# A change to a kernel

A Trainium2 kernel in Tile. Each change is traced through the code before it is run; then its result is given, and at the end why.

## The inputs

From the reference program:

~~~python
D_MODEL = 1024
BATCH = 1
SEQ = 1024
DEPTH = 2
HEAD_DIM = 64
D_MIX = D_MODEL
HA = (D_MIX // 2) // (2 * HEAD_DIM)
HB = (D_MIX // 4) // HEAD_DIM
HC = (D_MIX // 4) // HEAD_DIM
WA = HA * 2 * HEAD_DIM
WB = HB * HEAD_DIM
WC = HC * HEAD_DIM
ROT_DIM = HEAD_DIM // 4
ROPE_THETA = 500000.0
Q_BLOCK = 128
LN_EPS = 1e-5
SUBLN_EPS = 1e-5
DEEPNORM_ALPHA = (2 * DEPTH) ** 0.25
DEEPNORM_BETA = (8 * DEPTH) ** -0.25
SPLIT_SIZES = (WA, WA, WA, WA, WB, WB, WB, HB, WB, WC, WC, WC, WC)
VALUE_SEGMENTS = (2, 6, 11)
D_IN = sum(SPLIT_SIZES)
SPLIT_POINTS = tuple(int(v) for v in np.cumsum(SPLIT_SIZES)[:-1])
kernel_name = 'hybrid_diff_fox_stickbreak_heads'
_drawn_inputs = setup_inputs
def setup_inputs(seed: int = 0) -> dict:
    key = jax.random.key(seed)
    ks = jax.random.split(key, 13)
    x = jax.random.normal(ks[0], (BATCH, SEQ, D_MODEL), jnp.float32)
    ln_in_g = 1.0 + 0.02 * jax.random.normal(ks[1], (D_MODEL,), jnp.float32)
    ln_in_b = 0.02 * jax.random.normal(ks[2], (D_MODEL,), jnp.float32)
    col_scale = jnp.concatenate([
        jnp.full((n,), DEEPNORM_BETA if i in VALUE_SEGMENTS else 1.0, jnp.float32)
        for i, n in enumerate(SPLIT_SIZES)])
    w_in = (jax.random.normal(ks[3], (DEPTH, D_MODEL, D_IN), jnp.float32)
            * (D_MODEL ** -0.5) * col_scale)
    b_forget = 1.0 + 0.1 * jax.random.normal(ks[4], (DEPTH, HB), jnp.float32)
    lambda_q1 = 0.1 * jax.random.normal(ks[5], (DEPTH, HEAD_DIM), jnp.float32)
    lambda_k1 = 0.1 * jax.random.normal(ks[6], (DEPTH, HEAD_DIM), jnp.float32)
    lambda_q2 = 0.1 * jax.random.normal(ks[7], (DEPTH, HEAD_DIM), jnp.float32)
    lambda_k2 = 0.1 * jax.random.normal(ks[8], (DEPTH, HEAD_DIM), jnp.float32)
    subln_g = 1.0 + 0.02 * jax.random.normal(ks[9], (DEPTH, 2 * HEAD_DIM), jnp.float32)
    w_out = (jax.random.normal(ks[10], (DEPTH, D_MIX, D_MODEL), jnp.float32)
             * (D_MIX ** -0.5) * DEEPNORM_BETA)
    ln_g = 1.0 + 0.02 * jax.random.normal(ks[11], (DEPTH, D_MODEL), jnp.float32)
    ln_b = 0.02 * jax.random.normal(ks[12], (DEPTH, D_MODEL), jnp.float32)
    return {'x': x, 'ln_in_g': ln_in_g, 'ln_in_b': ln_in_b, 'w_in': w_in,
            'b_forget': b_forget, 'lambda_q1': lambda_q1, 'lambda_k1': lambda_k1,
            'lambda_q2': lambda_q2, 'lambda_k2': lambda_k2, 'subln_g': subln_g,
            'w_out': w_out, 'ln_g': ln_g, 'ln_b': ln_b}
def setup_inputs(seed=0):
    import zlib
    import numpy as np
    out = dict(_drawn_inputs(seed))
    spreads = {}
    factors = {'b_forget': 64.0,
     'lambda_q1': 5.308,
     'lambda_q2': 3.882,
     'lambda_k2': 5.603,
     'subln_g': 8.0}
    for name, (base, spread) in spreads.items():
        noise = np.random.default_rng([zlib.crc32(name.encode()), seed]).standard_normal(out[name].shape)
        drawn = base * np.exp(spread * noise) if base else spread * noise
        out[name] = __import__('jax').numpy.asarray(drawn.astype(out[name].dtype))
    for name, factor in factors.items():
        out[name] = (out[name] * factor).astype(out[name].dtype)
    return out
~~~

## The kernel

This version passes the check below.

~~~python
import math
from contextlib import ExitStack
import concourse.bass as bass
import concourse.tile as tile
from concourse import mybir
from concourse._compat import with_exitstack
F32 = mybir.dt.float32
F32R = mybir.dt.float32r
AF = mybir.ActivationFunctionType
ALU = mybir.AluOpType
PSUM = bass.MemoryType.PSUM
DRAM = bass.MemoryType.DRAM
P = 128
D = 1024
S = 1024
NB = S // P
NK = D // P
DEPTH = 2
HALF = 512
EPS = 1e-5
ALPHA = (2 * DEPTH) ** 0.25
QSCALE = 0.125
AQ, AK, AV, AG = 0, 512, 1024, 1536
BQ, BK, BV, BF, BG = 2048, 2304, 2560, 2816, 2820
CQ, CK, CV, CG = 3076, 3332, 3588, 3844
def f32(ap):
    return ap.bitcast(F32)
def row_pieces(n):
    cut = {640: 384, 768: 384, 896: 512, 1024: 512}.get(n, n)
    return [(0, cut)] + ([(cut, n)] if cut < n else [])
SCORE_US = [2 * sum(0.0945 if b - a == P else (b - a) / 2370 for a, b in row_pieces((i + 1) * P)) for i in range(NB)]
LAG = (0, 1, 2, 4)
@with_exitstack
def tile_trunk(ctx, tc, x, ln_in_g, ln_in_b, w_in, b_forget, lambda_q1, lambda_k1, lambda_q2,
               lambda_k2, subln_g, w_out, ln_g, ln_b, c_ident, c_mask, c_tri, c_rope, out):
    nc = tc.nc
    const = ctx.enter_context(tc.tile_pool(name="const", bufs=1))
    sb = ctx.enter_context(tc.tile_pool(name="sb", bufs=1))
    tiny = ctx.enter_context(tc.tile_pool(name="tiny", bufs=3))
    ps = ctx.enter_context(tc.tile_pool(name="ps", bufs=1, space=PSUM))
    dr = ctx.enter_context(tc.tile_pool(name="dr", bufs=1, space=DRAM))
    bufs = {"hT": 4, "K": 4, "Q1": 8, "Q2": 4, "e": 4, "wT": 2, "v": 2, "praw": 2, "y": 2, "gate": 1,
            "ou": 2, "wraw": 3, "whi": 5, "wlo": 5, "xy": 1, "yp": 1, "cs": 1}
    pbufs = {"acc": 2, "S": 4, "T": 2}
    def big(tag, name, shape=(P, S), dt=F32):
        return sb.tile(list(shape), dt, tag=tag, name=name, bufs=bufs[tag])
    def bank(tag, name, shape=(P, HALF)):
        return ps.tile(list(shape), F32, tag=tag, name=name, bufs=pbufs[tag])
    ident = const.tile([P, P], F32, name="ident")
    mask = const.tile([P, D + P], F32, name="mask")
    mhalf = const.tile([P, 4], F32, name="mhalf")
    h_dram = [dr.tile([S, D], F32, name=f"h_dram{l}") for l in range(DEPTH)]
    y_dram = [dr.tile([D, S], F32, name=f"y_dram{l}") for l in range(DEPTH)]
    c_dram = [dr.tile([NB * 4, P], F32, name=f"c_dram{l}") for l in range(DEPTH)]
    def load_gb(g_row, b_row, key):
        gt, bt = big("praw", f"lng_{key}"), big("praw", f"lnb_{key}")
        nc.sync.dma_start(gt, g_row.partition_broadcast(P))
        nc.sync.dma_start(bt, b_row.partition_broadcast(P))
        return gt, bt
    def norm_block(r, gt, bt, key, on_act=False):
        mv = tiny.tile([P, 2], F32, tag="mv", name=f"mv_{key}")
        if on_act:
            junk = big("Q1", f"junk_{key}", (P, HALF))
            sm = tiny.tile([P, 4], F32, tag="sm", name=f"sm_{key}")
            for a in range(2):
                nc.scalar.activation(junk, r[:, a * HALF:(a + 1) * HALF], AF.Copy, accum_out=sm[:, a:a + 1])
            nc.vector.tensor_scalar(mv[:, 0:1], sm[:, 0:1], sm[:, 1:2], 1.0 / D, ALU.add, ALU.mult)
            nc.vector.tensor_scalar(mv[:, 1:2], mv[:, 0:1], -1.0, None, ALU.mult)
            for a in range(2):
                nc.scalar.activation(junk, r[:, a * HALF:(a + 1) * HALF], AF.Square, bias=mv[:, 1:2],
                                     accum_out=sm[:, 2 + a:3 + a])
            nc.vector.tensor_tensor(mv[:, 1:2], sm[:, 2:3], sm[:, 3:4], ALU.add)
            nc.vector.tensor_scalar(mv[:, 1:2], mv[:, 1:2], 1.0 / D, None, ALU.mult)
        else:
            st = tiny.tile([P, 2, 6], F32, tag="st", name=f"st_{key}")
            for a in range(2):
                nc.vector.bn_stats(st[:, a, :], r[:, a * HALF:(a + 1) * HALF])
            nc.vector.bn_aggr(mv, st)
        rs = tiny.tile([P, 1], F32, tag="rs", name=f"rs_{key}")
        nc.gpsimd.tensor_scalar(rs, mv[:, 1:2], EPS, None, ALU.add)
        nc.gpsimd.tensor_tensor(rs, rs, mhalf[:, 0:1], ALU.pow)
        nc.vector.scalar_tensor_tensor(r, r, mv[:, 0:1], gt, ALU.subtract, ALU.mult)
        nc.vector.scalar_tensor_tensor(r, r, rs, bt, ALU.mult, ALU.add)
        return r
    def new_ht(key):
        return [[big("hT", f"hT_{key}_{a}_{b}", (P, NK, HALF), F32R) for b in range(2)] for a in range(2)]
    def spread(h, blk, hts, key):
        half, c = divmod(blk, 4)
        hi, lo = hts[half]
        cols = slice(c * P, (c + 1) * P)
        for n in range(2):
            t = bank("T", f"ht_ps_{key}_{n}")
            for k in range(4):
                m = (4 * n + k) * P
                nc.tensor.transpose(out=t[:, k * P:(k + 1) * P], in_=h[:, m:m + P], identity=ident)
            t3 = t.rearrange("p (k s) -> p k s", k=4)
            hs = hi[:, 4 * n:4 * n + 4, cols]
            nc.scalar.copy(hs, t3)
            nc.vector.tensor_tensor(lo[:, 4 * n:4 * n + 4, cols], t3, f32(hs), ALU.subtract)
    def split_w(raw, shape, key, lo_engine=None):
        hi, lo = big("whi", f"whi_{key}", shape, F32R), big("wlo", f"wlo_{key}", shape, F32R)
        nc.scalar.copy(hi, raw)
        (lo_engine or nc.gpsimd).tensor_tensor(lo, raw, f32(hi), ALU.subtract)
        return hi, lo
    def load_w(layer, col, n, key, lo_engine=None):
        kn = 4 if n == P else 2
        res = []
        for k in range(0, NK, kn):
            raw = big("wraw", f"wr_{key}_{k}", (P, kn, n))
            src = w_in[layer, k * P:(k + kn) * P, col:col + n].rearrange("(k p) c -> p k c", p=P)
            nc.sync.dma_start(raw, src)
            hi, lo = split_w(raw, (P, kn, n), f"{key}_{k}", lo_engine)
            res += [(hi[:, j, :], lo[:, j, :]) for j in range(kn)]
        return res
    def proj_cols(hts, w, evac, key):
        for half in range(2):
            hhi, hlo = hts[half]
            acc = bank("acc", f"acc_{key}_{half}")
            for k in range(NK):
                whi, wlo = w[k]
                nc.tensor.matmul(acc, lhsT=whi, rhs=hhi[:, k, :], start=k == 0, stop=False)
                nc.tensor.matmul(acc, lhsT=whi, rhs=hlo[:, k, :], start=False, stop=False)
                nc.tensor.matmul(acc, lhsT=wlo, rhs=hhi[:, k, :], start=False, stop=k == NK - 1)
                yield 0.65
            evac(half, acc)
    def proj_rows(hts, ws, n, evac, key):
        for blk in range(NB):
            hhi, hlo = hts[blk // 4]
            c = slice((blk % 4) * P, (blk % 4 + 1) * P)
            acc = bank("acc", f"acr_{key}_{blk}")
            for k in range(NK):
                whi, wlo = ws[k]
                nc.tensor.matmul(acc[:, :n], lhsT=hhi[:, k, c], rhs=whi, start=k == 0, stop=False)
                nc.tensor.matmul(acc[:, :n], lhsT=hhi[:, k, c], rhs=wlo, start=False, stop=False)
                nc.tensor.matmul(acc[:, :n], lhsT=hlo[:, k, c], rhs=whi, start=False, stop=k == NK - 1)
                yield 0.33
            evac(blk, acc)
    def split_rows(src, dst, cols, scale):
        for s in range(2):
            a, b = slice(64 * s, 64 * s + 64), slice(64 - 64 * s, 128 - 64 * s)
            hi = dst[s][a, cols]
            nc.scalar.activation(hi, src[a], AF.Copy, scale=scale)
            if scale == 1.0:
                nc.vector.tensor_tensor(dst[s][b, cols], src[a], f32(hi), ALU.subtract)
            else:
                nc.vector.scalar_tensor_tensor(dst[s][b, cols], src[a], scale, f32(hi), ALU.mult, ALU.subtract)
    def swapped(q1, key, halves):
        res = [[None, None], [None, None]]
        for half in halves:
            for s in range(2):
                q2 = big("Q2", f"Q2_{key}_{s}_{half}", (P, HALF), F32R)
                nc.sync.dma_start(f32(q2)[0:64], f32(q1[s][half])[64:128])
                nc.sync.dma_start(f32(q2)[64:128], f32(q1[s][half])[0:64])
                res[s][half] = q2
        return res
    def proj_gate(layer, hts, col, y, key):
        w = load_w(layer, col, P, f"g{key}")
        def evac(half, acc):
            cs = slice(half * HALF, (half + 1) * HALF)
            g = big("gate", f"gate_{key}_{half}", (P, HALF))
            nc.scalar.activation(g, acc, AF.Silu)
            nc.vector.tensor_tensor(y[:, cs], y[:, cs], g, ALU.mult)
        yield from proj_cols(hts, w, evac, f"g{key}")
    def proj_v(layer, hts, col, n, key, fx=None, ws=None):
        v = big("v", f"v_{key}", (P, NB, 256))
        ws = ws or load_w(layer, col, n, f"v{key}")
        def evac(blk, acc):
            nc.vector.tensor_copy(v[:, blk, :], acc[:, :256])
            if fx is not None:
                x_t, bias = fx
                nc.vector.tensor_tensor(x_t[:, blk * 4:blk * 4 + 4], acc[:, 256:260], bias, ALU.add)
        yield from proj_rows(hts, ws, n, evac, f"v{key}")
        return v
    def proj_heads(layer, hts, col, is_q, key, rope=None):
        scale = QSCALE if is_q else 1.0
        res = [[None, None], [None, None]] if is_q else [None, None]
        raw = big("praw", f"praw_{key}") if rope is not None else None
        def dest(half):
            if is_q:
                for s in range(2):
                    res[s][half] = big("Q1", f"Q1_{key}_{s}_{half}", (P, HALF), F32R)
                return [res[s][half] for s in range(2)], slice(0, HALF)
            if half == 0:
                for s in range(2):
                    res[s] = big("K", f"K_{key}_{s}", (P, S), F32R)
            return res, slice(half * HALF, (half + 1) * HALF)
        def evac(half, acc):
            if rope is None:
                d, cs = dest(half)
                split_rows(acc, d, cs, scale)
                return
            hs = slice(half * HALF, (half + 1) * HALF)
            nc.scalar.activation(raw[:, hs], acc, AF.Copy, scale=scale)
            xy, yp = big("xy", f"xy_{key}_{half}", (64, HALF)), big("yp", f"yp_{key}_{half}", (32, HALF))
            for s in range(2):
                r0 = 64 * s
                nc.sync.dma_start(xy[16 * s:16 * s + 16], raw[r0:r0 + 16, hs])
                nc.sync.dma_start(xy[32 + 16 * s:32 + 16 * s + 8], raw[r0 + 8:r0 + 16, hs])
                nc.sync.dma_start(xy[32 + 16 * s + 8:32 + 16 * s + 16], raw[r0:r0 + 8, hs])
            nc.gpsimd.tensor_tensor(xy, xy, rope[:, hs], ALU.mult)
            nc.sync.dma_start(yp, xy[32:64])
            nc.gpsimd.tensor_tensor(xy[0:32], xy[0:32], yp, ALU.add)
            for s in range(2):
                nc.sync.dma_start(raw[64 * s:64 * s + 16, hs], xy[16 * s:16 * s + 16])
            d, cs = dest(half)
            split_rows(raw[:, hs], d, cs, 1.0)
        yield from proj_cols(hts, load_w(layer, col, P, key), evac, key)
        return res
    def scores(i, kst, q1, q2, key):
        half, rows = i // 4, slice((i % 4) * P, (i % 4 + 1) * P)
        res = []
        for a, b in row_pieces((i + 1) * P):
            sc = bank("S", f"S_{key}_{a}")
            nc.tensor.matmul(sc[:, :b - a], lhsT=q1[half][:, rows], rhs=kst[:, a:b], start=True, stop=False)
            nc.tensor.matmul(sc[:, :b - a], lhsT=q2[half][:, rows], rhs=kst[:, a:b], start=False, stop=True)
            res.append((a, b, sc[:, :b - a]))
        return res
    def neg_max(pieces, other, e, key):
        lowest = 3.0e38
        for a, b, sc in pieces:
            nm = tiny.tile([P, 1], F32, tag="nm", name=f"nm_{key}_{a}", bufs=6)
            nc.vector.tensor_tensor_reduce(e[:, a:b], sc, other[:, a:b], -1.0, lowest, ALU.add, ALU.min, nm)
            lowest = nm
        return lowest
    def transposed(w, i, key):
        n = (i + 1) * P
        wt = big("wT", f"wT_{key}")
        for a in range(0, n, HALF):
            m = min(HALF, n - a)
            t = bank("T", f"T_{key}_{a}")
            for c in range(0, m, P):
                nc.tensor.transpose(out=t[:, c:c + P], in_=w[:, a + c:a + c + P], identity=ident)
            if a == 0:
                nc.scalar.copy(wt[:, a:a + m], t[:, :m])
            else:
                nc.vector.tensor_copy(wt[:, a:a + m], t[:, :m])
        return wt
    def attn_a(layer, head, kst, q1, q2, v, vcol, y, nlam, sg):
        key = f"A{layer}{head}"
        z1 = tiny.tile([P, NB], F32, tag="z1", name=f"z1_{key}", bufs=2)
        ws, wts, ous = {}, {}, {}
        def soft(i):
            n = (i + 1) * P
            es = []
            for s in range(2):
                k2 = f"{key}_{i}_{s}"
                sc = scores(i, kst[s], q1[s], q2[s], k2)
                e = big("e", f"e_{k2}")
                nm = neg_max(sc, mask[:, D + P - n:], e, k2)
                z = z1[:, i:i + 1] if s == 0 else tiny.tile([P, 1], F32, tag="z2", name=f"z2_{k2}")
                nc.scalar.activation(e[:, :n], e[:, :n], AF.Exp, bias=nm, scale=-1.0, accum_out=z)
                es.append(e)
            c = tiny.tile([P, 1], F32, tag="c", name=f"c_{key}_{i}")
            nc.vector.reciprocal(c, z)
            nc.vector.scalar_tensor_tensor(c, c, nlam, z1[:, i:i + 1], ALU.mult, ALU.mult)
            nc.vector.scalar_tensor_tensor(es[0][:, :n], es[1][:, :n], c, es[0][:, :n], ALU.mult, ALU.add)
            ws[i] = es[0]
            return 2 * SCORE_US[i]
        def turn(i):
            wts[i] = transposed(ws.pop(i), i, f"{key}_{i}")
            return 0.11 * (i + 1)
        def mix(i):
            wt = wts.pop(i)
            o = bank("T", f"O_{key}_{i}")
            for j in range(i + 1):
                nc.tensor.matmul(o[:, :P], lhsT=wt[:, j * P:(j + 1) * P], rhs=v[:, j, vcol:vcol + P],
                                 start=j == 0, stop=j == i)
            if i % 4 == 0:
                ous[i // 4] = big("ou", f"ou_{key}_{i}", (P, 4, P))
            nc.vector.tensor_copy(ous[i // 4][:, i % 4, :], o[:, :P])
            return 0.22 * (i + 1)
        def close(i):
            if i % 4 != 3:
                return 0.0
            ou, cs = ous.pop(i // 4), slice(i - 3, i + 1)
            t = bank("T", f"To_{key}_{i}")
            ss = tiny.tile([P, 4], F32, tag="ss", name=f"ss_{key}_{i}", bufs=2)
            rs = tiny.tile([P, 4], F32, tag="rsa", name=f"rsa_{key}_{i}", bufs=2)
            for b in range(4):
                nc.scalar.activation(t[:, b * P:(b + 1) * P], ou[:, b, :], AF.Square, scale=P ** -0.5,
                                     accum_out=ss[:, b:b + 1])
            nc.vector.scalar_tensor_tensor(rs, z1[:, cs], EPS, z1[:, cs], ALU.mult, ALU.mult)
            nc.vector.tensor_tensor(rs, rs, ss, ALU.add)
            nc.gpsimd.tensor_tensor(rs, rs, mhalf, ALU.pow)
            for b in range(4):
                nc.vector.tensor_scalar(ou[:, b, :], ou[:, b, :], rs[:, b:b + 1], None, ALU.mult)
                nc.tensor.transpose(out=t[:, b * P:(b + 1) * P], in_=ou[:, b, :], identity=ident)
            nc.vector.tensor_scalar(y[:, (i - 3) * P:(i + 1) * P], t, sg, None, ALU.mult)
            return 0.44
        return [(i, soft, turn, mix, close) for i in range(NB)]
    def attn_pair(layer, kind, pair, kst, q1, q2, v, y, negc=None):
        key = f"{kind}{layer}{pair}"
        ws, wts = {}, {}
        def soft(i):
            n = (i + 1) * P
            for s in range(2):
                k2 = f"{key}_{i}_{s}"
                sc = scores(i, kst[s], q1[s], q2[s], k2)
                if kind == "B":
                    diag = negc[s][:, n - P:n]
                    nc.gpsimd.tensor_tensor(diag, diag, mask[:, D:], ALU.add)
                    w = big("e", f"e_{k2}")
                    nm = neg_max(sc, negc[s], w, k2)
                    z = tiny.tile([P, 1], F32, tag="z2", name=f"z2_{k2}")
                    nc.scalar.activation(w[:, :n], w[:, :n], AF.Exp, bias=nm, scale=-1.0, accum_out=z)
                    nc.vector.reciprocal(z, z)
                    nc.vector.tensor_scalar(w[:, :n], w[:, :n], z, None, ALU.mult)
                else:
                    f, w = big("e", f"f_{k2}"), big("e", f"s_{k2}")
                    for a, b, p in sc:
                        nc.scalar.activation(f[:, a:b], p, AF.Sigmoid, scale=-1.0)
                        nc.scalar.activation(w[:, a:b], p, AF.Sigmoid)
                    fr = f[:, :n][:, ::-1]
                    nc.vector.tensor_tensor_scan(fr, fr, mask[:, :n], 0.0, ALU.mult, ALU.max)
                    nc.gpsimd.memset(w[:, n - 1:n], 0.0)
                    nc.vector.tensor_tensor(w[:, :n - 1], w[:, :n - 1], f[:, 1:n], ALU.mult)
                ws[i, s] = w
            return 2 * SCORE_US[i]
        def turn(i):
            wts[i] = [transposed(ws.pop((i, s)), i, f"{key}_{i}_{s}") for s in range(2)]
            return 0.22 * (i + 1)
        def mix(i):
            wt = wts.pop(i)
            o = bank("T", f"O_{key}_{i}")
            for j in range(i + 1):
                for s in range(2):
                    vc = (2 * pair + s) * 64
                    nc.tensor.matmul(o[64 * s:64 * s + 64, :P], lhsT=v[:, j, vc:vc + 64],
                                     rhs=wt[s][:, j * P:(j + 1) * P], start=j == 0, stop=j == i)
            nc.vector.tensor_copy(y[:, i * P:(i + 1) * P], o[:, :P])
            return 0.24 * (i + 1)
        order = range(NB) if kind == "C" else range(NB - 1, -1, -1)
        return [(i, soft, turn, mix, None) for i in order]
    def layer_scalars(layer):
        lam_init = 0.8 - 0.6 * math.exp(-0.3 * layer)
        ex = []
        for n, (a, b) in enumerate(((lambda_q1, lambda_k1), (lambda_q2, lambda_k2))):
            lt = big("ou", f"lt_{layer}{n}", (P, 2, 64))
            nc.sync.dma_start(lt[:, 0, :], a[layer].partition_broadcast(P))
            nc.sync.dma_start(lt[:, 1, :], b[layer].partition_broadcast(P))
            d = tiny.tile([P, 1], F32, tag="ld", name=f"ld_{layer}{n}", bufs=2)
            nc.vector.tensor_tensor_reduce(lt[:, 0, :], lt[:, 0, :], lt[:, 1, :], 1.0, 0.0, ALU.mult, ALU.add, d)
            nc.scalar.activation(d, d, AF.Exp)
            ex.append(d)
        nlam = tiny.tile([P, 1], F32, tag="nlam", name=f"nlam_{layer}", bufs=2)
        nc.vector.scalar_tensor_tensor(nlam, ex[1], -lam_init, ex[0], ALU.add, ALU.subtract)
        sg = tiny.tile([P, 1], F32, tag="sg", name=f"sg_{layer}", bufs=2)
        nc.sync.dma_start(sg, subln_g[layer].unsqueeze(1))
        nc.vector.tensor_scalar(sg, sg, 1.0 - lam_init, None, ALU.mult)
        bias = tiny.tile([P, 4], F32, tag="bf", name=f"bf_{layer}", bufs=2)
        nc.sync.dma_start(bias, b_forget[layer].partition_broadcast(P))
        return nlam, sg, bias
    def forget(layer, xt):
        n = NB * 4
        def t(nm):
            return tiny.tile([P, n], F32, tag=f"fg{nm}", name=f"fg{nm}_{layer}", bufs=1)
        a, u, w, d = t("a"), t("u"), t("w"), t("d")
        tri = big("ou", f"tri_{layer}", (P, 2, P))
        nc.sync.dma_start(tri, c_tri)
        nc.vector.scalar_tensor_tensor(a, xt, -1.0, xt, ALU.mult, ALU.max)
        nc.scalar.activation(u, a, AF.Exp, scale=-1.0)
        nc.vector.tensor_scalar(w, u, 1.0, None, ALU.add)
        nc.vector.scalar_tensor_tensor(d, w, -1.0, u, ALU.add, ALU.subtract)
        nc.vector.reciprocal(a, w)
        nc.vector.tensor_tensor(d, d, a, ALU.mult)
        nc.scalar.activation(w, w, AF.Ln)
        nc.vector.tensor_tensor(w, w, d, ALU.subtract)
        nc.vector.scalar_tensor_tensor(xt, xt, 0.0, w, ALU.min, ALU.subtract)
        c = bank("T", f"cps_{layer}")
        nc.tensor.matmul(c[:, :n], lhsT=tri[:, 0, :], rhs=xt, start=True, stop=False)
        for b in range(1, NB):
            nc.tensor.matmul(c[:, 4 * b:n], lhsT=tri[:, 1, :], rhs=xt[:, :n - 4 * b], start=False, stop=b == NB - 1)
        nc.vector.tensor_scalar(u, c[:, :n], -1.0, None, ALU.mult)
        ct = bank("T", f"ctp_{layer}")
        nc.tensor.transpose(out=ct[:n, :P], in_=u, identity=ident)
        cs = big("ou", f"cs_{layer}", (n, P))
        nc.vector.tensor_copy(cs, ct[:n, :P])
        nc.sync.dma_start(c_dram[layer], cs)
        negc = []
        cv = c_dram[layer].rearrange("(b h) s -> h b s", h=4)
        pair = big("v", f"negc_{layer}", (P, 2, NB, P))
        for hh, m in enumerate((big("cs", f"negc_{layer}0", (P, NB, P)), big("praw", f"negc_{layer}1", (P, NB, P)),
                                pair[:, 0], pair[:, 1])):
            nc.sync.dma_start(m, cv[hh].partition_broadcast(P))
            negc.append(m.rearrange("p b s -> p (b s)"))
        return negc
    OUT_ORDER = (6, 7, 0, 1, 2, 3, 4, 5)
    def load_wout(layer):
        halves = []
        def take(tag):
            name = f"wo_{layer}_{len(halves)}"
            size = {"K": 2, "v": 4, "cs": 2}.get(tag, 1)
            t = big(tag, name, (P, size, HALF), F32R)
            halves.extend(t[:, m, :] for m in range(size))
        for tag, count in (("K", 2), ("Q1", 4), ("xy", 1), ("yp", 1), ("cs", 1), ("Q1", 4), ("Q2", 4), ("K", 2), ("v", 2)):
            for _ in range(count):
                take(tag)
        res = {}
        for n, e in enumerate(OUT_ORDER):
            his, los = halves[4 * n:4 * n + 2], halves[4 * n + 2:4 * n + 4]
            for a in range(2):
                raw = big("wraw", f"wor_{layer}_{e}_{a}", (P, HALF))
                nc.sync.dma_start(raw, w_out[layer, e * P:(e + 1) * P, a * HALF:(a + 1) * HALF])
                nc.scalar.copy(his[a], raw)
                nc.vector.tensor_tensor(los[a], raw, f32(his[a]), ALU.subtract)
            res[e] = list(zip(his, los))
        return res
    def out_block(layer, blk, wo, ylast, key):
        rows = slice(blk * P, (blk + 1) * P)
        yhi, ylo = big("e", f"yhi_{key}", (P, NK, P), F32R), big("e", f"ylo_{key}", (P, NK, P), F32R)
        for e0, en in ((0, 4), (4, 1), (6, 2)):
            raw = big("wraw", f"yr_{key}_{e0}", (P, en, P))
            nc.sync.dma_start(raw, y_dram[layer][e0 * P:(e0 + en) * P, rows].rearrange("(k p) s -> p k s", p=P))
            nc.scalar.copy(yhi[:, e0:e0 + en, :], raw)
            nc.gpsimd.tensor_tensor(ylo[:, e0:e0 + en, :], raw, f32(yhi[:, e0:e0 + en, :]), ALU.subtract)
        r = big("y", f"r_{key}")
        nc.sync.dma_start(r, h_dram[layer][rows, :])
        accs = [bank("S", f"aco_{key}_{a}") for a in range(2)]
        for a in range(2):
            cs = slice(a * HALF, (a + 1) * HALF)
            for n, e in enumerate(OUT_ORDER):
                whi, wlo = wo[e][a]
                if e == 5:
                    yh, yl = ylast[0][:, rows], ylast[1][:, rows]
                else:
                    yh, yl = yhi[:, e, :], ylo[:, e, :]
                nc.tensor.matmul(accs[a], lhsT=yh, rhs=whi, start=n == 0, stop=False)
                nc.tensor.matmul(accs[a], lhsT=yh, rhs=wlo, start=False, stop=False)
                nc.tensor.matmul(accs[a], lhsT=yl, rhs=whi, start=False, stop=n == NK - 1)
            nc.vector.scalar_tensor_tensor(r[:, cs], r[:, cs], ALPHA, accs[a], ALU.mult, ALU.add)
        return r
    nc.vector.memset(mhalf, -0.5)
    gt = bt = wv0 = None
    hts = new_ht("0")
    for blk in range(NB):
        r = big("e" if blk < 4 else "K", f"x_{blk}")
        nc.sync.dma_start(r, x[0, blk * P:(blk + 1) * P, :])
        if blk == 0:
            gt, bt = load_gb(ln_in_g, ln_in_b, "in")
            nc.sync.dma_start(ident, c_ident)
            wv0 = load_w(0, CV, 256, "vC00", nc.vector)
        norm_block(r, gt, bt, f"in{blk}", blk % 2 == 1)
        spread(r, blk, hts, f"in{blk}")
        nc.sync.dma_start(h_dram[0][blk * P:(blk + 1) * P, :], r)
    nc.sync.dma_start(mask, c_mask)
    COLS = {"q": {"C": CQ, "A": AQ, "B": BQ}, "k": {"C": CK, "A": AK, "B": BK}, "g": {"C": CG, "A": AG, "B": BG}}
    EBASE = {"A": 0, "B": 4, "C": 6}
    START = ("vC0", "qC0", "kC0")
    FOLLOW = {"C0": ("qC1", "kC1", "qA0"), "C1": ("kA0", "vA0", "gC0", "qA1"), "A0": ("kA1", "gC1", "vA2", "qA2"),
              "A1": ("kA2", "gA0", "qA3"), "A2": ("kA3", "gA1", "vB0"), "A3": ("qB0", "kB0", "gA2"),
              "B0": ("qB1", "kB1", "gA3"), "B1": ("gB0", "gB1")}
    for layer in range(DEPTH):
        got, vs, ys, extra = {}, {}, {}, {}
        def project(step):
            op, kind, n = step[0], step[1], int(step[2])
            u = step[1:]
            key = f"{op}{kind}{layer}{n}"
            if op in "qk":
                got[step] = yield from proj_heads(layer, hts, COLS[op][kind] + P * n, op == "q", key,
                                                  extra["rope"] if kind == "A" else None)
                if op == "q":
                    got["2" + u] = swapped(got[step], key, (1, 0) if kind == "B" else (0, 1))
            elif op == "v":
                col, width = {"C": (CV, 256), "A": (AV + P * n, 256), "B": (BV, 260)}[kind]
                fx = None
                if kind == "B":
                    xt = tiny.tile([P, NB * 4], F32, tag="fx", name=f"fx_{layer}", bufs=1)
                    fx = (xt, extra["bias"])
                vs[u] = vs[f"{kind}{n + 1}"] = yield from proj_v(
                    layer, hts, col, width, key, fx, wv0 if layer == 0 and kind == "C" else None)
                if kind == "B":
                    extra["negc"] = forget(layer, xt)
            else:
                y = ys.pop(u)
                yield from proj_gate(layer, hts, COLS["g"][kind] + P * n, y, key)
                if u != "B1":
                    e = EBASE[kind] + n
                    nc.sync.dma_start(y_dram[layer][e * P:(e + 1) * P, :], y)
                    return
                extra["ylast"] = yl = (big("wT", f"ylhi_{layer}", (P, S), F32R), big("wT", f"yllo_{layer}", (P, S), F32R))
                for a in range(2):
                    cs = slice(a * HALF, (a + 1) * HALF)
                    nc.scalar.copy(yl[0][:, cs], y[:, cs])
                    nc.vector.tensor_tensor(yl[1][:, cs], y[:, cs], f32(yl[0][:, cs]), ALU.subtract)
        for step in START:
            for _ in project(step):
                pass
        extra["rope"] = big("cs", f"rope_{layer}", (64, S))
        nc.sync.dma_start(extra["rope"], c_rope)
        nlam, sg, extra["bias"] = layer_scalars(layer)
        pipe, cursor, finished = [], 0, {}
        def advance():
            nonlocal cursor
            cost = 0.0
            for stage, lag in reversed(list(enumerate(LAG))):
                at = cursor - lag
                if 0 <= at < len(pipe):
                    u, blk = pipe[at]
                    if blk[1 + stage] is not None:
                        cost += blk[1 + stage](blk[0])
                    if stage == len(LAG) - 1:
                        finished[u] = finished.get(u, 0) + 1
            cursor += 1
            return cost
        for u, steps in FOLLOW.items():
            kind, m = u[0], int(u[1])
            key = f"{kind}{layer}{m}"
            q1, kst, q2 = got.pop("q" + u), got.pop("k" + u), got.pop("2" + u)
            y = ys[u] = big("y", f"y_{key}")
            if kind == "A":
                blocks = attn_a(layer, m, kst, q1, q2, vs[u], (m % 2) * P, y, nlam, sg)
            else:
                blocks = attn_pair(layer, kind, m, kst, q1, q2, vs[u], y,
                                   extra["negc"][2 * m:2 * m + 2] if kind == "B" else None)
            pipe += [(u, blk) for blk in blocks]
            fill_all = sum({"v": 21.0}.get(st[0], 10.4) for st in steps)
            attn_all = 2 * sum(SCORE_US) + (0.33 if kind == "A" else 0.46) * 36
            filled = attended = 0.0
            for step in steps:
                if step[0] == "g":
                    while finished.get(step[1:], 0) < NB:
                        attended += advance()
                for cost in project(step):
                    filled += cost
                    while cursor < len(pipe) and attended / attn_all < filled / fill_all:
                        attended += advance()
            while cursor < len(pipe):
                advance()
        ylast = extra["ylast"]
        gt, bt = load_gb(ln_g[layer], ln_b[layer], f"l{layer}")
        wo = load_wout(layer)
        last = layer == DEPTH - 1
        nxt = None if last else new_ht(str(layer + 1))
        for blk in range(NB):
            key = f"o{layer}{blk}"
            r = out_block(layer, blk, wo, ylast, key)
            norm_block(r, gt, bt, key)
            rows = slice(blk * P, (blk + 1) * P)
            if last:
                nc.sync.dma_start(out[0, rows, :], r)
            else:
                spread(r, blk, nxt, key)
                nc.sync.dma_start(h_dram[layer + 1][rows, :], r)
        hts = nxt
_INS = ["x", "ln_in_g", "ln_in_b", "w_in", "b_forget", "lambda_q1", "lambda_k1", "lambda_q2",
        "lambda_k2", "subln_g", "w_out", "ln_g", "ln_b"]
def _constants():
    import numpy as np
    ident = np.eye(P, dtype=np.float32)
    qi, ki = np.arange(P)[:, None], np.arange(P)[None, :]
    inv = np.float32(500000.0) ** (-np.arange(0, 16, 2, dtype=np.float32) / np.float32(16))
    ang = (np.arange(S, dtype=np.float32)[:, None] * inv[None, :].astype(np.float32)).astype(np.float32)
    cos, sin = np.cos(ang).T.astype(np.float32), np.sin(ang).T.astype(np.float32)
    return {
        "c_ident": ident,
        "c_mask": np.concatenate([ident[:, ::-1], np.zeros((P, D - P), np.float32),
                                  np.where(ki <= qi, 0.0, -1e30).astype(np.float32)], axis=1),
        "c_tri": np.stack([(qi <= ki).astype(np.float32), np.ones((P, P), np.float32)], axis=1),
        "c_rope": np.concatenate([np.tile(np.concatenate([cos, cos]), (2, 1)),
                                  np.tile(np.concatenate([-sin, sin]), (2, 1))]),
    }
def kernel(**inputs):
    import numpy as np
    import concourse.bacc as bacc
    from concourse.bass_utils import run_bass_kernel_spmd
    nc = bacc.Bacc("TRN2", target_bir_lowering=False, num_devices=1)
    arrays, args = {}, []
    for name, a in [(n, inputs[n]) for n in _INS] + list(_constants().items()):
        a = np.ascontiguousarray(a)
        arrays[f"in_{name}_dram"] = a
        args.append(nc.dram_tensor(f"in_{name}_dram", a.shape, mybir.dt.from_np(a.dtype), kind="ExternalInput").ap())
    args.append(nc.dram_tensor("out_dram", (1, S, D), F32, kind="ExternalOutput").ap())
    with tile.TileContext(nc) as tc:
        tile_trunk(tc, *args)
    r = run_bass_kernel_spmd(nc, [arrays], core_ids=[0])
    return r.results[0]["out_dram"]
~~~

## The check

Each version is built for the chip and then run in the instruction-level simulator with its race detector on. The run must end, and the outputs must be finite and agree with the reference within bounds. A version can fail by a data race, a semaphore race, a deadlock, NaN or inf, wrong values, a read of memory that it has not written, or a refusal by the build. The simulator fills memory that was never written with NaN and refuses most reads of bytes that still belong to an earlier tile. Tile gives a tile its slot at its first write; tiles of one tag take their slots in the order in which the code first writes them, while other ready work may be reordered; a deadlock over slots is found when the kernel is built. The race detector takes semaphore waits and drains, with what follows from them, as order. Queue order serves between TensorE's matmuls and transposes, except in the row-tile case below; on another engine it does not order a compute instruction's write after an earlier compute instruction's read, whatever the distance. It also counts as data races, when nothing orders them, two engines on one PSUM bank and 32-partition quadrant, reads included; two matmuls from different row tiles of one tiling mode into one bank and quadrant; and two Pool instructions in which different Q7 cores both read or both write the same 16 partitions, the cores being counted from each operand's start partition. A wait on an engine's compute instruction covers its earlier compute instructions. Most reads of SBUF or PSUM bytes last written under another tensor's name are refused, padding included.

## Change 1, to the kernel above

~~~diff
--- before.py
+++ after.py
@@ -29,7 +29,8 @@
     cut = {640: 384, 768: 384, 896: 512, 1024: 512}.get(n, n)
     return [(0, cut)] + ([(cut, n)] if cut < n else [])
 SCORE_US = [2 * sum(0.0945 if b - a == P else (b - a) / 2370 for a, b in row_pieces((i + 1) * P)) for i in range(NB)]
-LAG = (0, 1, 2, 4)
+LAG = (0, 1, 2, 3, 5)
+PARTNER = list(range(8, 16)) + list(range(8)) + list(range(16, 32))
 @with_exitstack
 def tile_trunk(ctx, tc, x, ln_in_g, ln_in_b, w_in, b_forget, lambda_q1, lambda_k1, lambda_q2,
                lambda_k2, subln_g, w_out, ln_g, ln_b, c_ident, c_mask, c_tri, c_rope, out):
@@ -40,7 +41,7 @@
     ps = ctx.enter_context(tc.tile_pool(name="ps", bufs=1, space=PSUM))
     dr = ctx.enter_context(tc.tile_pool(name="dr", bufs=1, space=DRAM))
     bufs = {"hT": 4, "K": 4, "Q1": 8, "Q2": 4, "e": 4, "wT": 2, "v": 2, "praw": 2, "y": 2, "gate": 1,
-            "ou": 2, "wraw": 3, "whi": 5, "wlo": 5, "xy": 1, "yp": 1, "cs": 1}
+            "ou": 2, "wraw": 3, "whi": 5, "wlo": 5, "xy": 1, "cos": 1, "sin": 1}
     pbufs = {"acc": 2, "S": 4, "T": 2}
     def big(tag, name, shape=(P, S), dt=F32):
         return sb.tile(list(shape), dt, tag=tag, name=name, bufs=bufs[tag])
@@ -53,7 +54,7 @@
     y_dram = [dr.tile([D, S], F32, name=f"y_dram{l}") for l in range(DEPTH)]
     c_dram = [dr.tile([NB * 4, P], F32, name=f"c_dram{l}") for l in range(DEPTH)]
     def load_gb(g_row, b_row, key):
-        gt, bt = big("praw", f"lng_{key}"), big("praw", f"lnb_{key}")
+        gt, bt = big("cos", f"lng_{key}"), big("sin", f"lnb_{key}")
         nc.sync.dma_start(gt, g_row.partition_broadcast(P))
         nc.sync.dma_start(bt, b_row.partition_broadcast(P))
         return gt, bt
@@ -165,16 +166,15 @@
         v = big("v", f"v_{key}", (P, NB, 256))
         ws = ws or load_w(layer, col, n, f"v{key}")
         def evac(blk, acc):
-            nc.vector.tensor_copy(v[:, blk, :], acc[:, :256])
+            nc.scalar.copy(v[:, blk, :], acc[:, :256])
             if fx is not None:
                 x_t, bias = fx
                 nc.vector.tensor_tensor(x_t[:, blk * 4:blk * 4 + 4], acc[:, 256:260], bias, ALU.add)
         yield from proj_rows(hts, ws, n, evac, f"v{key}")
         return v
-    def proj_heads(layer, hts, col, is_q, key, rope=None):
+    def proj_heads(layer, hts, col, is_q, key, rope, done):
         scale = QSCALE if is_q else 1.0
         res = [[None, None], [None, None]] if is_q else [None, None]
-        raw = big("praw", f"praw_{key}") if rope is not None else None
         def dest(half):
             if is_q:
                 for s in range(2):
@@ -185,27 +185,20 @@
                     res[s] = big("K", f"K_{key}_{s}", (P, S), F32R)
             return res, slice(half * HALF, (half + 1) * HALF)
         def evac(half, acc):
-            if rope is None:
-                d, cs = dest(half)
-                split_rows(acc, d, cs, scale)
-                return
-            hs = slice(half * HALF, (half + 1) * HALF)
-            nc.scalar.activation(raw[:, hs], acc, AF.Copy, scale=scale)
-            xy, yp = big("xy", f"xy_{key}_{half}", (64, HALF)), big("yp", f"yp_{key}_{half}", (32, HALF))
-            for s in range(2):
-                r0 = 64 * s
-                nc.sync.dma_start(xy[16 * s:16 * s + 16], raw[r0:r0 + 16, hs])
-                nc.sync.dma_start(xy[32 + 16 * s:32 + 16 * s + 8], raw[r0 + 8:r0 + 16, hs])
-                nc.sync.dma_start(xy[32 + 16 * s + 8:32 + 16 * s + 16], raw[r0:r0 + 8, hs])
-            nc.gpsimd.tensor_tensor(xy, xy, rope[:, hs], ALU.mult)
-            nc.sync.dma_start(yp, xy[32:64])
-            nc.gpsimd.tensor_tensor(xy[0:32], xy[0:32], yp, ALU.add)
-            for s in range(2):
-                nc.sync.dma_start(raw[64 * s:64 * s + 16, hs], xy[16 * s:16 * s + 16])
+            src = acc
+            if rope is not None:
+                hs = slice(half * HALF, (half + 1) * HALF)
+                src = big("praw", f"praw_{key}_{half}", (P, HALF))
+                other = big("xy", f"xy_{key}_{half}", (P, HALF))
+                nc.vector.stream_shuffle(other, acc, PARTNER)
+                nc.vector.tensor_tensor(src, acc, rope[0][:, hs], ALU.mult)
+                nc.gpsimd.tensor_tensor(other, other, rope[1][:, hs], ALU.mult)
+                nc.gpsimd.tensor_tensor(src, src, other, ALU.add)
             d, cs = dest(half)
-            split_rows(raw[:, hs], d, cs, 1.0)
+            split_rows(src, d, cs, scale)
+            if half == 1:
+                done(res)
         yield from proj_cols(hts, load_w(layer, col, P, key), evac, key)
-        return res
     def scores(i, kst, q1, q2, key):
         half, rows = i // 4, slice((i % 4) * P, (i % 4 + 1) * P)
         res = []
@@ -272,8 +265,8 @@
         def close(i):
             if i % 4 != 3:
                 return 0.0
-            ou, cs = ous.pop(i // 4), slice(i - 3, i + 1)
-            t = bank("T", f"To_{key}_{i}")
+            ou, cs = ous[i // 4], slice(i - 3, i + 1)
+            t = bank("T", f"sq_{key}_{i}")
             ss = tiny.tile([P, 4], F32, tag="ss", name=f"ss_{key}_{i}", bufs=2)
             rs = tiny.tile([P, 4], F32, tag="rsa", name=f"rsa_{key}_{i}", bufs=2)
             for b in range(4):
@@ -284,10 +277,17 @@
             nc.gpsimd.tensor_tensor(rs, rs, mhalf, ALU.pow)
             for b in range(4):
                 nc.vector.tensor_scalar(ou[:, b, :], ou[:, b, :], rs[:, b:b + 1], None, ALU.mult)
+            return 0.0
+        def emit(i):
+            if i % 4 != 3:
+                return 0.0
+            ou = ous.pop(i // 4)
+            t = bank("T", f"To_{key}_{i}")
+            for b in range(4):
                 nc.tensor.transpose(out=t[:, b * P:(b + 1) * P], in_=ou[:, b, :], identity=ident)
             nc.vector.tensor_scalar(y[:, (i - 3) * P:(i + 1) * P], t, sg, None, ALU.mult)
             return 0.44
-        return [(i, soft, turn, mix, close) for i in range(NB)]
+        return [(i, soft, turn, mix, close, emit) for i in range(NB)]
     def attn_pair(layer, kind, pair, kst, q1, q2, v, y, negc=None):
         key = f"{kind}{layer}{pair}"
         ws, wts = {}, {}
@@ -330,12 +330,12 @@
             nc.vector.tensor_copy(y[:, i * P:(i + 1) * P], o[:, :P])
             return 0.24 * (i + 1)
         order = range(NB) if kind == "C" else range(NB - 1, -1, -1)
-        return [(i, soft, turn, mix, None) for i in order]
+        return [(i, soft, turn, mix, None, None) for i in order]
     def layer_scalars(layer):
         lam_init = 0.8 - 0.6 * math.exp(-0.3 * layer)
         ex = []
         for n, (a, b) in enumerate(((lambda_q1, lambda_k1), (lambda_q2, lambda_k2))):
-            lt = big("ou", f"lt_{layer}{n}", (P, 2, 64))
+            lt = big("gate", f"lt_{layer}{n}", (P, 2, 64))
             nc.sync.dma_start(lt[:, 0, :], a[layer].partition_broadcast(P))
             nc.sync.dma_start(lt[:, 1, :], b[layer].partition_broadcast(P))
             d = tiny.tile([P, 1], F32, tag="ld", name=f"ld_{layer}{n}", bufs=2)
@@ -355,7 +355,7 @@
         def t(nm):
             return tiny.tile([P, n], F32, tag=f"fg{nm}", name=f"fg{nm}_{layer}", bufs=1)
         a, u, w, d = t("a"), t("u"), t("w"), t("d")
-        tri = big("ou", f"tri_{layer}", (P, 2, P))
+        tri = big("gate", f"tri_{layer}", (P, 2, P))
         nc.sync.dma_start(tri, c_tri)
         nc.vector.scalar_tensor_tensor(a, xt, -1.0, xt, ALU.mult, ALU.max)
         nc.scalar.activation(u, a, AF.Exp, scale=-1.0)
@@ -373,13 +373,13 @@
         nc.vector.tensor_scalar(u, c[:, :n], -1.0, None, ALU.mult)
         ct = bank("T", f"ctp_{layer}")
         nc.tensor.transpose(out=ct[:n, :P], in_=u, identity=ident)
-        cs = big("ou", f"cs_{layer}", (n, P))
+        cs = big("gate", f"cs_{layer}", (n, P))
         nc.vector.tensor_copy(cs, ct[:n, :P])
         nc.sync.dma_start(c_dram[layer], cs)
         negc = []
         cv = c_dram[layer].rearrange("(b h) s -> h b s", h=4)
         pair = big("v", f"negc_{layer}", (P, 2, NB, P))
-        for hh, m in enumerate((big("cs", f"negc_{layer}0", (P, NB, P)), big("praw", f"negc_{layer}1", (P, NB, P)),
+        for hh, m in enumerate((big("cos", f"negc_{layer}0", (P, NB, P)), big("sin", f"negc_{layer}1", (P, NB, P)),
                                 pair[:, 0], pair[:, 1])):
             nc.sync.dma_start(m, cv[hh].partition_broadcast(P))
             negc.append(m.rearrange("p b s -> p (b s)"))
@@ -389,10 +389,10 @@
         halves = []
         def take(tag):
             name = f"wo_{layer}_{len(halves)}"
-            size = {"K": 2, "v": 4, "cs": 2}.get(tag, 1)
+            size = {"K": 2, "v": 4}.get(tag, 1)
             t = big(tag, name, (P, size, HALF), F32R)
             halves.extend(t[:, m, :] for m in range(size))
-        for tag, count in (("K", 2), ("Q1", 4), ("xy", 1), ("yp", 1), ("cs", 1), ("Q1", 4), ("Q2", 4), ("K", 2), ("v", 2)):
+        for tag, count in (("K", 2), ("Q1", 4), ("praw", 2), ("xy", 1), ("ou", 1), ("Q1", 4), ("Q2", 4), ("K", 2), ("v", 2)):
             for _ in range(count):
                 take(tag)
         res = {}
@@ -446,8 +446,8 @@
     COLS = {"q": {"C": CQ, "A": AQ, "B": BQ}, "k": {"C": CK, "A": AK, "B": BK}, "g": {"C": CG, "A": AG, "B": BG}}
     EBASE = {"A": 0, "B": 4, "C": 6}
     START = ("vC0", "qC0", "kC0")
-    FOLLOW = {"C0": ("qC1", "kC1", "qA0"), "C1": ("kA0", "vA0", "gC0", "qA1"), "A0": ("kA1", "gC1", "vA2", "qA2"),
-              "A1": ("kA2", "gA0", "qA3"), "A2": ("kA3", "gA1", "vB0"), "A3": ("qB0", "kB0", "gA2"),
+    FOLLOW = {"C0": ("qC1", "kC1", "vA0"), "C1": ("qA0", "kA0", "gC0"), "A0": ("qA1", "kA1", "gC1", "vA2"),
+              "A1": ("qA2", "kA2", "gA0"), "A2": ("qA3", "kA3", "gA1", "vB0"), "A3": ("qB0", "kB0", "gA2"),
               "B0": ("qB1", "kB1", "gA3"), "B1": ("gB0", "gB1")}
     for layer in range(DEPTH):
         got, vs, ys, extra = {}, {}, {}, {}
@@ -456,10 +456,12 @@
             u = step[1:]
             key = f"{op}{kind}{layer}{n}"
             if op in "qk":
-                got[step] = yield from proj_heads(layer, hts, COLS[op][kind] + P * n, op == "q", key,
-                                                  extra["rope"] if kind == "A" else None)
-                if op == "q":
-                    got["2" + u] = swapped(got[step], key, (1, 0) if kind == "B" else (0, 1))
+                def done(res):
+                    got[step] = res
+                    if op == "q":
+                        got["2" + u] = swapped(res, key, (1, 0) if kind == "B" else (0, 1))
+                yield from proj_heads(layer, hts, COLS[op][kind] + P * n, op == "q", key,
+                                      extra["rope"] if kind == "A" else None, done)
             elif op == "v":
                 col, width = {"C": (CV, 256), "A": (AV + P * n, 256), "B": (BV, 260)}[kind]
                 fx = None
@@ -485,8 +487,11 @@
         for step in START:
             for _ in project(step):
                 pass
-        extra["rope"] = big("cs", f"rope_{layer}", (64, S))
-        nc.sync.dma_start(extra["rope"], c_rope)
+        extra["rope"] = []
+        for n, tag in enumerate(("cos", "sin")):
+            t = big(tag, f"{tag}_{layer}")
+            nc.sync.dma_start(t, c_rope[n])
+            extra["rope"].append(t)
         nlam, sg, extra["bias"] = layer_scalars(layer)
         pipe, cursor, finished = [], 0, {}
         def advance():
@@ -556,8 +561,8 @@
         "c_mask": np.concatenate([ident[:, ::-1], np.zeros((P, D - P), np.float32),
                                   np.where(ki <= qi, 0.0, -1e30).astype(np.float32)], axis=1),
         "c_tri": np.stack([(qi <= ki).astype(np.float32), np.ones((P, P), np.float32)], axis=1),
-        "c_rope": np.concatenate([np.tile(np.concatenate([cos, cos]), (2, 1)),
-                                  np.tile(np.concatenate([-sin, sin]), (2, 1))]),
+        "c_rope": np.stack([np.concatenate([cos, cos, np.ones((48, S), np.float32)] * 2),
+                            np.concatenate([-sin, sin, np.zeros((48, S), np.float32)] * 2)]),
     }
 def kernel(**inputs):
     import numpy as np
~~~

### Trace

**Step 1. The diff, hunk by hunk.**
- `LAG` becomes five stages (0,1,2,3,5). `PARTNER` is new, 32 indices.
- `bufs`: tags `yp` and `cs` go; `cos` and `sin` come, one slot each.
- `load_gb` moves from `praw` to `cos`/`sin`.
- `proj_v`: the copy out of `acc` moves from VectorE to ScalarE.
- `proj_heads`: RoPE by `stream_shuffle` and full-height tables. `praw` and `xy` are [128,512]. `done` runs inside `evac`.
- Attention A: `close` is split into `close` (bank `sq_`) and `emit` (bank `To_`). Pairs B and C get a second `None`.
- `lt`, `tri`, `cs_` move from tag `ou` to `gate`. The first two `negc` tiles move to `cos` and `sin`.
- `load_wout` has a new tag list.
- `FOLLOW` is reordered. `project` uses `done`. Two rope loads replace one. `c_rope` gets shape (2,128,1024).

**Step 2. Pipeline stages.** Stages are soft 0, turn 1, mix 2, close 3, emit 5. Tuples are `(i, soft, turn, mix, close, emit)`, so `blk[1 + stage]` reaches index 5 and every tuple has six entries. `finished` counts at `stage == len(LAG) - 1`, the emit stage. For C0, block 7 finishes at cursor 12; `gC0` runs when the pipe holds 16. For C1 it is cursor 20 of 24. For B1, block 63 finishes at cursor 68, beyond 64; `0 <= at < len(pipe)` tolerates that, and nothing is appended afterwards. Nothing is left undrained before `load_wout`.

**Step 3. `ou` over close and emit.** In A0, mix(0) makes ou_0 at position 2 and mix(3) fills it at 5. close(3) runs at 6 and emit(3) at 8, where it is popped. mix(4) makes ou_4 at 6, close(7) is at 10, emit(7) at 12. A1's mix(0) is at 10, after emit(3); its mix(4) is at 14, after emit(7). Two slots suffice. `close` reads `ous[i // 4]` without popping, so `emit` still finds it.

**Step 4. Bank `sq_`.** ScalarE writes it and nobody reads it. Could its unread bytes leave a stale read or a bank conflict? `To_` is its own tile, wholly written by four transposes before `tensor_scalar(y..., t, sg...)`. The next user of the `sq_` slot waits for its writers through the release. T tiles are needed in code order, and each first write depends only on earlier code: `sq_` on the mixes before it, `To_` on the scaled `ou`. PSUM is still 2+4+2 = 8 banks. No cycle arises.

**Step 5. `proj_v`.** ScalarE reads `acc[:, :256]`; for vB0 VectorE reads `acc[:, 256:260]`, the same bank and quadrants on two engines. The PSUM page of the Trainium skill says even two reads collide there, so this pair needs an order. Both accesses go through one tile, and Tile serializes any same-bank pair of two engines within a tensor, at bank granularity. The pair is therefore ordered although the columns are disjoint. A ScalarE copy from PSUM to fp32 SBUF is legal.

**Step 6. RoPE arithmetic.** `PARTNER` is 8..15, 0..7, 16..31: 8+8+16 = 32 entries. It is its own inverse, so the mask's direction does not matter. The shuffle acts per 32 partitions. In quadrants 0 and 2, rows 0-7 exchange with 8-15. Quadrants 1 and 3 are swapped too, but table row 32+r lies in the 48 zero rows, so the finite value becomes 0, and cos is 1 there. Row r<8 gives x1·cos − x2·sin; row 8+r gives x2·cos + x1·sin, as the old DMAs built. Each half-table has 8+8+48 = 64 rows, doubled to 128; the stack is (2,128,1024), and `c_rope[n]` fits a [128,1024] tile.

The scale 0.125 now comes after the rotation, in `split_rows`. It is a power of two, so the result is unchanged.

**Step 7. Operand legality.** `stream_shuffle(other, acc, PARTNER)` reads PSUM and writes SBUF; the Vector engine page lists STREAM_SHUFFLE at 1× with a PSUM operand. `tensor_tensor(src, acc, rope[0][:, hs])` has one PSUM input. Both Pool operations use SBUF only and start at partition 0 in every operand, so each Q7 core keeps its own partitions. `scalar_tensor_tensor` in `split_rows` takes `src[a]` and `hi`, both starting at 0 or both at 64, so the start quadrants agree. All rows of `src` and `other` are written before they are read.

**Step 8. `done`.** The old `swapped` ran after the last `evac`; now it runs at the end of `evac(1, ...)`, and the last yield precedes that. Both Q1 halves exist then. `op`, `u`, `step` belong to one generator call.

**Step 9. `cos`/`sin` slots.** Order: lng_in, cos_0, negc_00, lng_l0, cos_1. cos_0 is last read by kA3's evacuation; A2 lists qA3, kA3, gA1, vB0, so all readers precede `forget`. Could kA3 hang on something behind negc? Its K slots come from A1 and its Q1 predecessor from A1, both already emitted. The negc tiles are last read in B1, before `load_gb`. cos_1 waits only for layer 0's norms. No cycle.

**Step 10. `gate`, one slot.** lt_0 dies at its reduce before lt_1 is written. tri follows gA1's gates; its last reader is the cumulative matmul. cs_ is written from `ct`, which derives from that matmul, so tri is free. cs_ leaves by DMA before gA2's gate. All fit in 2 KiB.

**Step 11. `v`, `Q1`, `Q2`, `K`, `y`.** v: vC0, vA0, then vA2 after gC1, which forces C1's mixes; vB0 after gA1, which frees vA0. The negc pair waits for A3's mixes, which need nothing of negc. Q1 has 8 slots, 4 per unit, so qA0 in C1 reuses C0's. Q2 has 4: qA1's swap waits for A0's remaining scores, which depend on already loaded A0 data and on e, S, T and wT tiles, none waiting for Q2_A1. K pairs alternate. y_A0 needs gC0 and y_A1 needs gC1, each emitted before. q and k always stand before their unit, and vA0 before A0.

**Step 12. `load_wout`.** Halves: K 4, Q1 4, praw 2, xy 1, ou 1, Q1 4, Q2 4, K 4, v 8: 32 = 8·4. Each [P,1,512] tile is 2 KiB, equal to its slot. Every tag's earlier users are finished by then.

**Step 13. Space.** Old: praw 8, xy 2, yp 2, cs 4 = 16 KiB. New: praw 4, xy 2, cos 4, sin 4 = 14 KiB. The total shrinks by 2 KiB.

**Step 14. Weighing.** No fault was reached. The riskiest new access is the pair of reads of one `acc` bank by ScalarE and VectorE in vB0; Tile's bank-level tracking within one tensor closes it. Next comes the shuffle out of PSUM, whose builder rules are not printed; the table of modes supports it. The forecast is a pass.

Verdict before the run: it passes the check (chance of passing: 86 in 100).

### Result

The version passed the check.

## Why change 1 passed

A near version deadlocked:

~~~text
DeadlockException: Deadlock detected!
Tile tri_0_4477 (needed by I-4478, InstDMACopy from kernel.py::359) is waiting for a slot of tag 'ou' of pool 'sb' (bufs=2); all of that tag's slots are held by ou_A02_0_3854, ou_A02_4_4215.
Tile e_A03_2_1_4687 (needed by I-4689, InstCustomDveAnt from kernel.py::215) is waiting for a slot of tag 'e' of pool 'sb' (bufs=4); all of that tag's slots are held by e_A02_7_0_4373, e_A03_0_0_4559, e_A03_1_0_4613, e_A03_2_0_4680.
[cut]
~~~

From that version to this one:

~~~diff
--- before.py
+++ after.py
@@ -336,5 +336,5 @@
         ex = []
         for n, (a, b) in enumerate(((lambda_q1, lambda_k1), (lambda_q2, lambda_k2))):
-            lt = big("ou", f"lt_{layer}{n}", (P, 2, 64))
+            lt = big("gate", f"lt_{layer}{n}", (P, 2, 64))
             nc.sync.dma_start(lt[:, 0, :], a[layer].partition_broadcast(P))
             nc.sync.dma_start(lt[:, 1, :], b[layer].partition_broadcast(P))
@@ -356,5 +356,5 @@
             return tiny.tile([P, n], F32, tag=f"fg{nm}", name=f"fg{nm}_{layer}", bufs=1)
         a, u, w, d = t("a"), t("u"), t("w"), t("d")
-        tri = big("ou", f"tri_{layer}", (P, 2, P))
+        tri = big("gate", f"tri_{layer}", (P, 2, P))
         nc.sync.dma_start(tri, c_tri)
         nc.vector.scalar_tensor_tensor(a, xt, -1.0, xt, ALU.mult, ALU.max)
@@ -374,5 +374,5 @@
         ct = bank("T", f"ctp_{layer}")
         nc.tensor.transpose(out=ct[:n, :P], in_=u, identity=ident)
-        cs = big("ou", f"cs_{layer}", (n, P))
+        cs = big("gate", f"cs_{layer}", (n, P))
         nc.vector.tensor_copy(cs, ct[:n, :P])
         nc.sync.dma_start(c_dram[layer], cs)
~~~

The easiest place to break was the scratch of `forget`, traced in A2's last step, `vB0`. With `LAG = (0, 1, 2, 3, 5)` A2 has positions 32 to 39. Its mix(4) issues at cursor 38, but emit(3), the last reader of the first `ou` tile, issues at 35 + 5 = 40. Cursor 40 comes only after A3's blocks join the pipe, so after `forget`. Both `ou` slots are then held.

The near version asked for a third: its message has `tri_0_4477` waiting while `ou_A02_0_3854` and `ou_A02_4_4215` hold the tag. The holders' emits need a `To_` bank of tag `T`. Tiles of one tag are first written in code order, and `cps_` and `ctp_`, which depend on `tri`, come first. That closes the cycle; this link is likely, as the message is cut. The waiting `e_A03_2_1_4687` is likely a consequence, since A2's last turn also needs `T`.

`tri = big("gate", ...)` and `cs = big("gate", ...)` prevent it: gA1's gates are done, `tri` ends at the cumulative matmul, `cs` leaves by DMA, and gA2 comes later. In the kernel before the change, close(3) issued at 35 + 4 = 39 and released the first `ou` tile. The slot-order rule comes from the stated check, the holders from the message.

The trace in hindsight. The forecast was right. Step 10 decided it: the order gA1, `tri`, `cs_`, gA2 on the single `gate` slot has no holder whose last reader comes later. Step 3's positions (mix(4) at 6, emit(3) at 8) hold, and carried over to A2 they give 38 and 40; the trace did not join them to `forget`, so it did not say why `ou` could not serve. Recounted: 32 halves in `load_wout`, 16 KiB against 14 KiB, cursors 12, 20 and 68. One sentence of step 9 is false for the `cos` and `sin` slots: `negc[2 * m:2 * m + 2]` gives B0 the two tiles there and B1 the pair in tag `v`, so the tiles in `cos` and `sin` are last read in B0, not B1. That is earlier than the trace said, and its conclusion stands. The pass settles, for the simulator and build only, the doubts about the shuffle out of PSUM and the two reads of `acc` in vB0. Behaviour on a chip: not run.

To carry over. When a pipeline stage that last reads a tile is moved to a larger lag, count where that read now issues against every other user of the same tag, and check whether it sits behind that user in another tag such as a PSUM one.
